# A change to a kernel

A Trainium2 kernel in Tile. Each change is traced through the code before it is run; then its result is given, and at the end why.

## The reference

~~~python
import numpy as np
def setup_inputs():
    batch, heads, seq, dim = 8, 12, 512, 64
    return {
        "Q": np.random.randn(batch, heads, seq, dim).astype(np.float32),
        "K": np.random.randn(batch, heads, seq, dim).astype(np.float32),
        "V": np.random.randn(batch, heads, seq, dim).astype(np.float32),
    }
def reference(Q: np.ndarray, K: np.ndarray, V: np.ndarray) -> np.ndarray:
    Q_feat = np.maximum(0, Q)
    K_feat = np.maximum(0, K)
    KV = np.einsum('bhkd,bhkv->bhdv', K_feat, V)
    K_sum = np.sum(K_feat, axis=2)
    numerator = np.einsum('bhqd,bhdv->bhqv', Q_feat, KV)
    denominator = np.einsum('bhqd,bhd->bhq', Q_feat, K_sum)
    return (numerator / (denominator[:, :, :, None] + 1e-10)).astype(np.float32)
import numpy as _np_drawn
_drawn = setup_inputs
def setup_inputs():
    _np_drawn.random.seed(103631162)
    return _drawn()
~~~

## The kernel

This version passes the check below.

~~~python
from concourse import mybir
import concourse.bass as bass
import concourse.tile as tile
def kernel_body(
    tc: tile.TileContext,
    Q: bass.AP,
    K: bass.AP,
    V: bass.AP,
    out: bass.AP,
):
    nc = tc.nc
    tc.close()
    tc.compile()
    B, H, S, D = Q.shape
    assert D == 64
    P = 128
    D1, D4 = D + 1, D + 4
    R = S * 4 // P
    RQ = 2 * R
    U = RQ // 2
    NO = B * H // 8
    assert NO * 8 == B * H and R == 16
    RING = 6
    NOUT = 9
    FETCH = 128
    RUNS = (1,) * 11
    HEAD = 4
    fp32 = mybir.dt.float32
    bf16 = mybir.dt.bfloat16
    Act = mybir.ActivationFunctionType
    Alu = mybir.AluOpType
    PE, PL, VE, AC, SP = nc.tensor, nc.gpsimd, nc.vector, nc.scalar, nc.sync
    def view(X):
        return X.rearrange("b h s d -> (b h s d)").rearrange("(n p f) -> n p f", p=P, f=RQ * D)
    Qr, Kr, Vr, Or = view(Q), view(K), view(V), view(out)
    def sb(name, shape, dt):
        return nc.alloc_sbuf_tensor(name, shape, dt)[:]
    handles = []
    def sems(*names):
        new = [nc.alloc_semaphore(n) for n in names]
        handles.extend(new)
        return new
    ident = sb("ident", [P, P], bf16)
    ident32 = sb("ident32", [P, P], fp32)
    mask_k = sb("mask_k", [P, 2], fp32)
    mask_v = sb("mask_v", [P, 2], fp32)
    mask_h = sb("mask_h", [P, 8, 2], fp32)
    k_all = sb("k_all", [P, RING, RQ, D], bf16)
    v_all = sb("v_all", [P, RING, RQ, D], bf16)
    q_all = sb("q_all", [P, RING + 1, U * P], bf16)
    o_sb = [sb(f"o_sb{i}", [P, RQ, D], fp32) for i in range(NOUT)]
    k8, v8 = o_sb[0], o_sb[1]
    q_sb = sb("q_sb", [P, U, P], bf16)
    qt_sb = sb("qt_sb", [P, U, P], bf16)
    kf = [sb(f"kf{i}", [P, R, 2, D], bf16) for i in range(2)]
    vo = [sb(f"vo{i}", [P, R, 2, D4], bf16) for i in range(2)]
    kvd = sb("kvd", [P, 8, 2 * D1], bf16)
    ot = sb("ot", [P, U, 8, 16], fp32)
    own = sb("own", [P, U, 8, 2], fp32)
    den = sb("den", [P, RQ], fp32)
    rec = [sb(f"rec{i}", [P, RQ], fp32) for i in range(2)]
    ps_kv = nc.alloc_psum_tensor("ps_kv", [P, 2, 512], fp32)[:]
    ps_q = [nc.alloc_psum_tensor(f"ps_q{i}", [P, 512], fp32)[:] for i in range(2)]
    ps_o = [nc.alloc_psum_tensor(f"ps_o{i}", [P, 1024], fp32)[:] for i in range(2)]
    ps_den = ps_q[1][:, 0:256].rearrange("p (u h c) -> p u h c", u=U, h=8)
    ID, STG, PR0, PR1, DEN, NRM0, NRM1, DV = sems(
        "id", "stg", "pr0", "pr1", "den", "nrm0", "nrm1", "dv")
    VC, KVD, OT = sems("vc", "kvd", "ot")
    CQ0, CQ1, CK0, CK1, CB0, CB1, CD, CO0, CO1 = sems(
        "cq0", "cq1", "ck0", "ck1", "cb0", "cb1", "cd", "co0", "co1")
    landed = {}
    ALL, LAST, FIN = sems("all", "last", "fin")
    stored = [sems(f"st{o}")[0] if o + NOUT < NO else ALL if o < NO - 2 else LAST for o in range(NO)]
    def land(name):
        landed[name], = sems(name)
        return landed[name]
    def at_line(eng):
        eng.addr_align(FETCH, offset=0, max_nops=0)
    def hold(eng):
        eng.wait_ge(ALL, 16 * (NOUT - 2))
        eng.wait_ge(LAST, 32)
        eng.sem_inc(FIN, 1)
    SP.dma_start(out=k8.rearrange("p r d -> p (r d)"), in_=Kr[0]).then_inc(land("k0"), 16)
    AC.dma_start(out=v8.rearrange("p r d -> p (r d)"), in_=Vr[0]).then_inc(land("v0"), 16)
    for eng in (PL, AC, VE):
        at_line(eng)
    PL.dma_start(out=q_all[:, RING], in_=Qr[0], single_packet=True).then_inc(land("q0"), 16)
    run_of = {0: 0}
    def slot(o):
        return (o - 1) % RING if o > 0 else RING
    def load(o, n):
        last, to = o + n - 1 - RING, slot(o)
        for X, tile_, c, freed in ((Kr, k_all, "k", [PR1]), (Vr, v_all, "v", [VC, PR1]), (Qr, q_all, "q", [STG])):
            if last > 0:
                for s in freed:
                    PL.wait_ge(s, last + 1)
            t = tile_ if c == "q" else tile_.rearrange("p n r d -> p n (r d)")
            PL.dma_start(out=t[:, to:to + n], in_=X[o:o + n].rearrange("n p f -> p n f"),
                         single_packet=True).then_inc(land(f"{c}{o}"), 16)
        for i in range(o, o + n):
            run_of[i] = o
    def store(eng, o):
        eng.wait_ge(NRM1, o + 2)
        kw = {"single_packet": True} if eng is PL else {}
        eng.dma_start(out=Or[o], in_=o_sb[(o + 2) % NOUT].rearrange("p r d -> p (r d)"), **kw).then_inc(stored[o], 16)
    PL.memset(ident, 0.0).then_inc(ID, 1)
    PL.wait_ge(ID, 1)
    PL.affine_select(out=ident, in_=ident, compare_op=Alu.not_equal, fill=1.0, base=0,
                     pattern=[[-1, P]], channel_multiplier=1).then_inc(ID, 1)
    o, done = 1, 0
    for n in RUNS:
        while done < o + n - 1 - RING - HEAD + 1:
            store(PL, done)
            done += 1
        load(o, n)
        o += n
    assert o == NO
    for i in range(done, NO - 2):
        store(PL, i)
    hold(PL)
    for i in range(NO - 2, NO):
        store(SP, i)
    seen = set()
    def arrived(eng, c, o):
        s = landed[f"{c}{run_of[o]}"]
        if (eng.engine, s.num) not in seen:
            seen.add((eng.engine, s.num))
            eng.wait_ge(s, 16)
    def back(j):
        for v in range(8):
            t = PE.transpose(ps_o[j][:, P * v:P * v + P], ot[:, 8 * j + v].rearrange("p h c -> p (h c)"), ident32)
        t.then_inc((CB0, CB1)[j], 1)
    def turn(i):
        PE.wait_ge(STG, i)
        for j in range(2):
            if j:
                PE.wait_ge(DEN, i)
            dst = ps_q[j].bitcast(bf16).rearrange("p (u f) -> p u f", u=U // 2)
            for u in range(U // 2):
                t = PE.transpose(dst[:, u], q_sb[:, j * (U // 2) + u], ident)
            t.then_inc((CQ0, CQ1)[j], 1)
        for g in range(2):
            if g == 0:
                PE.wait_ge(VC, i)
            PE.wait_ge((PR0, PR1)[g], i)
            for r in range(R):
                for half in range(2):
                    rows = slice(64 * half, 64 * half + 64)
                    t = PE.matmul(ps_kv[:, half, 0:2 * (D + 2)].rearrange("p (t d) -> p t d", t=2),
                                  kf[g][rows, r].rearrange("p s d -> p (s d)"), vo[g][rows, r, :, 1:D4 - 1],
                                  start=(g == 0 and r == 0), stop=(g == 1 and r == R - 1), skip_group_check=True)
            t.then_inc((CK0, CK1)[g], 1)
        PE.wait_ge(OT, i)
        back(0)
        back(1)
        PE.wait_ge(KVD, i)
        for u in range(U):
            t = PE.matmul(ps_den[:, u], qt_sb[:, u], kvd[:, :, 0:2 * D1:2 * D1 - 1],
                          start=True, stop=True, skip_group_check=True)
        t.then_inc(CD, 1)
        q = qt_sb.rearrange("p u (h c) -> p u h c", h=8)
        for j in range(2):
            PE.wait_ge((NRM0, NRM1)[j], i)
            ps = ps_o[j].rearrange("p (h u c) -> p h u c", h=4, u=U)
            for h in range(4):
                t = PE.matmul(ps[:, h], kvd[:, 4 * j + h, 1:2 * D + 1], q[:, :, 4 * j + h, :],
                              start=True, stop=True, skip_group_check=True)
            t.then_inc((CO0, CO1)[j], 1)
    with nc.Fori(1, NO + 1, engines=bass.OrderedEngineSet([PE.engine]), head_slot={PE.engine: 0}) as i:
        turn(i)
    PE.wait_ge(OT, NO + 1)
    back(0)
    back(1)
    hold(PE)
    def v_rows(o, g):
        rows = slice(R * g, R * g + R)
        return v_all[:, slot(o), rows] if o > 0 else v8[:, rows]
    def k_rows(o, g):
        rows = slice(R * g, R * g + R)
        return k_all[:, slot(o), rows] if o > 0 else k8[:, rows]
    def v_scalar(o):
        arrived(AC, "v", o)
        if o == 0:
            AC.wait_ge(ID, 4)
        AC.activation(vo[0][:, :, 1, 2:D + 2], v_rows(o, 0), Act.Copy, scale=mask_v[:, 1:2]).then_inc(VC, 1)
    v_scalar(0)
    for o in range(NO):
        for j in range(2):
            AC.wait_ge((CQ0, CQ1)[j], o + 1)
            AC.activation(qt_sb[:, j * (U // 2):(j + 1) * (U // 2)],
                          ps_q[j].bitcast(bf16).rearrange("p (u f) -> p u f", u=U // 2), Act.Relu)
        AC.wait_ge(CK1, o + 1)
        for s in range(2):
            for c in range(2):
                t = AC.copy(
                    kvd[64 * c:64 * c + 64, s::2, c * D1:c * D1 + D1].rearrange("p (g t) d -> p g t d", t=2),
                    ps_kv[64 * s:64 * s + 64, :, 0:2 * (D + 2)].rearrange(
                        "p g (t d) -> p g t d", t=2)[:, :, :, c:c + D1])
        t.then_inc(KVD, 1)
        if o + 1 < NO:
            v_scalar(o + 1)
        for j in range(2):
            AC.wait_ge((CO0, CO1)[j], o + 1)
            t = AC.copy(ot[:, :, 4 * j:4 * j + 4],
                        ps_o[j].rearrange("p (h u c) -> p u h c", h=4, u=U))
        t.then_inc(OT, 1)
    hold(AC)
    def prep(o, g):
        arrived(VE, "k", o)
        for s in range(2):
            VE.tensor_scalar(kf[g][:, :, s, :], k_rows(o, g), scalar1=0.0,
                             scalar2=mask_k[:, s:s + 1], op0=Alu.max, op1=Alu.mult)
        arrived(VE, "v", o)
        for t in range(1 + g):
            x = VE.tensor_scalar(vo[g][:, :, t, 2:D + 2], v_rows(o, g), scalar1=mask_v[:, t:t + 1],
                                 scalar2=None, op0=Alu.mult)
        x.then_inc((PR0, PR1)[g], 1)
    def stage(o):
        arrived(VE, "q", o)
        VE.tensor_copy(q_sb.rearrange("p u f -> p (u f)"), q_all[:, slot(o)]).then_inc(STG, 1)
    def norm(o):
        dst = o_sb[(o + 2) % NOUT]
        if o >= NOUT:
            VE.wait_ge(stored[o - NOUT], 16)
        VE.wait_ge(DV, 2 * o + 2 + DV0)
        if o == NOUT - 1:
            VE.wait_ge(VC, 1)
        for j in range(2):
            rs = slice(R * j, R * j + R)
            VE.wait_ge((CB0, CB1)[j], o + 2)
            VE.tensor_tensor(dst[:, rs], ps_o[j].rearrange("p (r d) -> p r d", d=D),
                             rec[o % 2][:, rs].unsqueeze(2).to_broadcast([P, R, D]),
                             op=Alu.mult).then_inc((NRM0, NRM1)[j], 1)
    def denominators(o):
        VE.wait_ge(CD, o + 1)
        VE.scalar_tensor_tensor(
            own.rearrange("p u h c -> p u (h c)"), ps_den.rearrange("p u h c -> p u (h c)"), 1e-10,
            mask_h.rearrange("p h c -> p (h c)").unsqueeze(1).to_broadcast([P, U, 16]),
            op0=Alu.add, op1=Alu.mult).then_inc(DEN, 1)
        VE.wait_ge(DEN, o + 2)
        VE.tensor_reduce(out=den.rearrange("p (u c) -> p u c", c=2), in_=own.rearrange("p u h c -> p u c h"),
                         op=Alu.add, axis=mybir.AxisListType.X).then_inc(DV, 1)
        VE.wait_ge(DV, 2 * o + 1 + DV0)
        VE.reciprocal(rec[o % 2], den).then_inc(DV, 1)
    for t in range(2):
        VE.memset(mask_v[:, t:t + 1], 0.0)
    VE.memset(kvd.rearrange("p h d -> p (h d)").bitcast(fp32), 0.0)
    VE.memset(ot.rearrange("p u h c -> p (u h c)"), 0.0).then_inc(OT, 1)
    ones = [vo[g][:, :, :, 1:D4 - 1][:, :, :, 0:D + 2:D1] for g in range(2)]
    VE.memset(ones[0], 0.0)
    VE.memset(ones[1], 0.0).then_inc(DV, 1)
    VE.wait_ge(DV, 1)
    for t in range(2):
        for half in range(2):
            b = 64 * half + 32 * t
            VE.memset(mask_v[b:b + 32, t:t + 1], 1.0)
            for g in range(2):
                VE.memset(ones[g][b:b + 32, :, t], 1.0)
    VE.wait_ge(ID, 2)
    VE.tensor_copy(ident32, ident).then_inc(ID, 1)
    VE.wait_ge(ID, 3)
    for c in range(2):
        VE.tensor_reduce(out=mask_h[:, :, c], in_=ident32.rearrange("p (h b) -> p h b", h=8),
                         op=Alu.add, axis=mybir.AxisListType.X)
    VE.tensor_reduce(out=mask_k, in_=ident32.rearrange("p (t s b) -> p s t b", t=4, s=2),
                     op=Alu.add, axis=mybir.AxisListType.XY).then_inc(ID, 1)
    DV0 = 1
    VE.wait_ge(ID, 4)
    for s in (DEN, NRM0, NRM1):
        VE.sem_inc(s, 1)
    prep(0, 0)
    prep(0, 1)
    stage(0)
    for o in range(NO):
        if o + 1 < NO:
            VE.wait_ge(CK0, o + 1)
            prep(o + 1, 0)
            stage(o + 1)
        if o > 0:
            norm(o - 1)
        denominators(o)
        if o + 1 < NO:
            prep(o + 1, 1)
    norm(NO - 1)
    hold(VE)
    SP.wait_ge(FIN, 4)
    used = sorted(s.num for s in handles)
    assert used == list(range(used[0], used[-1] + 1))
    SP.sem_clear(range(used[0], used[-1] + 1))
_INS = ['Q', 'K', 'V']
_OUTS = [((8, 12, 512, 64), 'float32')]
def kernel(**inputs):
    import numpy as _np
    import concourse.bacc as _bacc
    import concourse.tile as _tile
    from concourse import mybir as _mybir
    from concourse.bass_utils import run_bass_kernel_spmd as _run
    nc = _bacc.Bacc("TRN2", target_bir_lowering=False, num_devices=1)
    arrays, args = {}, []
    for name in _INS:
        a = _np.ascontiguousarray(inputs[name])
        if a.dtype.kind in "iu":
            a = a.astype(_np.int64)
        arrays[f"in_{name}_dram"] = a
        args.append(nc.dram_tensor(f"in_{name}_dram", a.shape, _mybir.dt.from_np(a.dtype), kind="ExternalInput").ap())
    for i, (shape, dtype) in enumerate(_OUTS):
        dt = _mybir.dt.from_np(_np.dtype(dtype))
        args.append(nc.dram_tensor(f"out_{i}_dram", shape, dt, kind="ExternalOutput").ap())
    with _tile.TileContext(nc) as tc:
        kernel_body(tc, *args)
    r = _run(nc, [arrays], core_ids=[0])
    got = tuple(r.results[0][f"out_{i}_dram"] for i in range(len(_OUTS)))
    return got[0]
~~~

## The check

Each version is built for the chip and then run in the instruction-level simulator with its race detector on. The run must end, and the outputs must be finite and agree with the reference within bounds. A version can fail by a data race, a semaphore race, a deadlock, NaN or inf, wrong values, a read of memory that it has not written, or a refusal by the build. The simulator fills memory that was never written with NaN and refuses most reads of bytes that still belong to an earlier tile. Tile gives a tile its slot at its first write; tiles of one tag take their slots in the order in which the code first writes them, while other ready work may be reordered; a deadlock over slots is found when the kernel is built.

## Change 1, to the kernel above

~~~diff
--- before.py
+++ after.py
@@ -9,6 +9,7 @@
     out: bass.AP,
 ):
     nc = tc.nc
+    nc.tensor.addr_align(256, offset=0, max_nops=0)
     tc.close()
     tc.compile()
     B, H, S, D = Q.shape
@@ -21,10 +22,9 @@
     NO = B * H // 8
     assert NO * 8 == B * H and R == 16
     RING = 6
-    NOUT = 9
-    FETCH = 128
-    RUNS = (1,) * 11
-    HEAD = 4
+    NOUT = 11
+    RUNS = (1, 1, 2, 2, 2, 1, 1, 1)
+    HEAD = 5
     fp32 = mybir.dt.float32
     bf16 = mybir.dt.bfloat16
     Act = mybir.ActivationFunctionType
@@ -53,7 +53,8 @@
     q_sb = sb("q_sb", [P, U, P], bf16)
     qt_sb = sb("qt_sb", [P, U, P], bf16)
     kf = [sb(f"kf{i}", [P, R, 2, D], bf16) for i in range(2)]
-    vo = [sb(f"vo{i}", [P, R, 2, D4], bf16) for i in range(2)]
+    vo_all = sb("vo", [P, 2, R, 2, D4], bf16)
+    vo = [vo_all[:, i] for i in range(2)]
     kvd = sb("kvd", [P, 8, 2 * D1], bf16)
     ot = sb("ot", [P, U, 8, 16], fp32)
     own = sb("own", [P, U, 8, 2], fp32)
@@ -74,16 +75,12 @@
     def land(name):
         landed[name], = sems(name)
         return landed[name]
-    def at_line(eng):
-        eng.addr_align(FETCH, offset=0, max_nops=0)
     def hold(eng):
         eng.wait_ge(ALL, 16 * (NOUT - 2))
         eng.wait_ge(LAST, 32)
         eng.sem_inc(FIN, 1)
     SP.dma_start(out=k8.rearrange("p r d -> p (r d)"), in_=Kr[0]).then_inc(land("k0"), 16)
     AC.dma_start(out=v8.rearrange("p r d -> p (r d)"), in_=Vr[0]).then_inc(land("v0"), 16)
-    for eng in (PL, AC, VE):
-        at_line(eng)
     PL.dma_start(out=q_all[:, RING], in_=Qr[0], single_packet=True).then_inc(land("q0"), 16)
     run_of = {0: 0}
     def slot(o):
@@ -166,11 +163,8 @@
                 t = PE.matmul(ps[:, h], kvd[:, 4 * j + h, 1:2 * D + 1], q[:, :, 4 * j + h, :],
                               start=True, stop=True, skip_group_check=True)
             t.then_inc((CO0, CO1)[j], 1)
-    with nc.Fori(1, NO + 1, engines=bass.OrderedEngineSet([PE.engine]), head_slot={PE.engine: 0}) as i:
+    with PE.Fori(1, NO + 2) as i:
         turn(i)
-    PE.wait_ge(OT, NO + 1)
-    back(0)
-    back(1)
     hold(PE)
     def v_rows(o, g):
         rows = slice(R * g, R * g + R)
@@ -181,7 +175,7 @@
     def v_scalar(o):
         arrived(AC, "v", o)
         if o == 0:
-            AC.wait_ge(ID, 4)
+            AC.wait_ge(ID, 5)
         AC.activation(vo[0][:, :, 1, 2:D + 2], v_rows(o, 0), Act.Copy, scale=mask_v[:, 1:2]).then_inc(VC, 1)
     v_scalar(0)
     for o in range(NO):
@@ -204,6 +198,10 @@
             t = AC.copy(ot[:, :, 4 * j:4 * j + 4],
                         ps_o[j].rearrange("p (h u c) -> p u h c", h=4, u=U))
         t.then_inc(OT, 1)
+    AC.wait_ge(KVD, NO)
+    AC.wait_ge(VC, NO)
+    AC.sem_inc(KVD, 1)
+    AC.sem_inc(VC, 1)
     hold(AC)
     def prep(o, g):
         arrived(VE, "k", o)
@@ -212,6 +210,8 @@
                              scalar2=mask_k[:, s:s + 1], op0=Alu.max, op1=Alu.mult)
         arrived(VE, "v", o)
         for t in range(1 + g):
+            if t and o:
+                VE.wait_ge(DV, 2 * o + DV0)
             x = VE.tensor_scalar(vo[g][:, :, t, 2:D + 2], v_rows(o, g), scalar1=mask_v[:, t:t + 1],
                                  scalar2=None, op0=Alu.mult)
         x.then_inc((PR0, PR1)[g], 1)
@@ -222,7 +222,8 @@
         dst = o_sb[(o + 2) % NOUT]
         if o >= NOUT:
             VE.wait_ge(stored[o - NOUT], 16)
-        VE.wait_ge(DV, 2 * o + 2 + DV0)
+        if o == NO - 1:
+            VE.wait_ge(DV, 2 * o + 2 + DV0)
         if o == NOUT - 1:
             VE.wait_ge(VC, 1)
         for j in range(2):
@@ -242,32 +243,22 @@
                          op=Alu.add, axis=mybir.AxisListType.X).then_inc(DV, 1)
         VE.wait_ge(DV, 2 * o + 1 + DV0)
         VE.reciprocal(rec[o % 2], den).then_inc(DV, 1)
-    for t in range(2):
-        VE.memset(mask_v[:, t:t + 1], 0.0)
-    VE.memset(kvd.rearrange("p h d -> p (h d)").bitcast(fp32), 0.0)
+    VE.memset(kvd.rearrange("p h d -> p (h d)").bitcast(fp32), 0.0).then_inc(DEN, 1)
     VE.memset(ot.rearrange("p u h c -> p (u h c)"), 0.0).then_inc(OT, 1)
-    ones = [vo[g][:, :, :, 1:D4 - 1][:, :, :, 0:D + 2:D1] for g in range(2)]
-    VE.memset(ones[0], 0.0)
-    VE.memset(ones[1], 0.0).then_inc(DV, 1)
-    VE.wait_ge(DV, 1)
-    for t in range(2):
-        for half in range(2):
-            b = 64 * half + 32 * t
-            VE.memset(mask_v[b:b + 32, t:t + 1], 1.0)
-            for g in range(2):
-                VE.memset(ones[g][b:b + 32, :, t], 1.0)
     VE.wait_ge(ID, 2)
     VE.tensor_copy(ident32, ident).then_inc(ID, 1)
     VE.wait_ge(ID, 3)
-    for c in range(2):
-        VE.tensor_reduce(out=mask_h[:, :, c], in_=ident32.rearrange("p (h b) -> p h b", h=8),
-                         op=Alu.add, axis=mybir.AxisListType.X)
+    VE.tensor_reduce(out=mask_v, in_=ident32.rearrange("p (a t b) -> p t a b", a=2, t=2),
+                     op=Alu.add, axis=mybir.AxisListType.XY).then_inc(ID, 1)
     VE.tensor_reduce(out=mask_k, in_=ident32.rearrange("p (t s b) -> p s t b", t=4, s=2),
-                     op=Alu.add, axis=mybir.AxisListType.XY).then_inc(ID, 1)
-    DV0 = 1
+                     op=Alu.add, axis=mybir.AxisListType.XY).then_inc(NRM0, 1)
+    VE.tensor_reduce(out=mask_h, in_=ident32.rearrange("p (h b) -> p h b", h=8).unsqueeze(2).to_broadcast([P, 8, 2, 16]),
+                     op=Alu.add, axis=mybir.AxisListType.X).then_inc(NRM1, 1)
     VE.wait_ge(ID, 4)
-    for s in (DEN, NRM0, NRM1):
-        VE.sem_inc(s, 1)
+    VE.tensor_copy(vo_all.rearrange("p g r t d -> p (g r) t d")[:, :, :, 1:D4 - 1][:, :, :, 0:D + 2:D1],
+                   mask_v.unsqueeze(1).unsqueeze(3).to_broadcast([P, 2 * R, 2, 2])).then_inc(ID, 1)
+    DV0 = 0
+    VE.wait_ge(ID, 5)
     prep(0, 0)
     prep(0, 1)
     stage(0)
@@ -281,8 +272,12 @@
         denominators(o)
         if o + 1 < NO:
             prep(o + 1, 1)
+    for s in (STG, PR0, PR1):
+        VE.wait_ge(s, NO)
+        VE.sem_inc(s, 1)
     norm(NO - 1)
     hold(VE)
+    SP.wait_ge(CO1, NO + 1)
     SP.wait_ge(FIN, 4)
     used = sorted(s.num for s in handles)
     assert used == list(range(used[0], used[-1] + 1))
~~~

### Trace

1. The hunks in order.
 - `nc.tensor.addr_align(256, ...)` is added before `tc.close()`.
 - `NOUT` 9→11, `RUNS` gains runs of two, `HEAD` 4→5; `o_sb`, `stored`, ring loads and store order follow.
 - `vo` becomes two views of `vo_all`.
 - The PL, AC and VE alignments are removed.
 - The PE loop becomes `PE.Fori(1, NO + 2)`, and the trailing `wait_ge(OT, NO + 1)`, `back(0)`, `back(1)` go.
 - `v_scalar(0)` waits `ID` 5.
 - AC adds one to `KVD` and `VC` at the end; VE adds one to `STG`, `PR0`, `PR1`.
 - The `DV` wait moves from `norm` into `prep`.
 - Mask and ones setup is rebuilt, `DV0` 1→0, and `DEN`, `NRM0`, `NRM1` get their first count from instructions.
 - SP waits `CO1` at `NO + 1`.

2. Space. `NO` = 96/8 = 12. Bytes per partition: `k_all` 24576, `v_all` 24576, `q_all` 28672, `o_sb` 11·8192 = 90112, `q_sb` and `qt_sb` 8192, `kf` 8192, `vo_all` 2·16·2·68·2 = 8704, `kvd` 2080, `ot` 8192, `own` 1024, `den` 128, `rec` 256, identities 768, masks 80. The sum is 205552. The Trainium skill gives about 208 KiB usable on trn2, leaving about 7,300. It fits.

3. Loads. `RUNS` sums to 11, so `o` ends at 12 and the assert holds. Runs start at 1, 2, 3, 5, 7, 9, 10, 11 with slots 0; 1; 2-3; 4-5; 0-1; 2; 3; 4, so no run wraps. Does the pair at 7 overwrite unread data? `last` = 7+2-1-6 = 2, so it waits for `PR1`, `VC` and `STG` at 3; orders 1 and 2, the former owners, are consumed by then. At 9, 10 and 11 `last` is 3, 4, 5, the owners of slots 2, 3, 4. For the pair at 5 `last` is 0 and the slots are fresh. `run_of[4] = 3` makes `arrived` use the pair's one semaphore, at 16. Casting stays on the GpSimd queue. Row counts per engine rise from 8 to 16, below the 64 descriptors of a packet if each row is one descriptor; the splitting inside the builder is not printed.

4. Stores. `o + NOUT < NO` holds only for order 0; orders 1 to 9 use `ALL`, nine stores, and `hold` asks 16·9 = 144. Orders 10 and 11 give `LAST` 32. The loop bound first exceeds zero at `o` = 11: 11+1-1-6-5+1 = 1, so `store(PL, 0)` precedes load 11. It needs `NRM1` 2, from `norm(0)`, which needs only early orders. No cycle. `norm(11)` writes slot 13 % 11 = 2, `norm(0)`'s buffer, and waits `stored[0]`.

5. Reuse of `k8` and `v8`. `norm(9)` writes `o_sb[0]`; its readers are VE instructions in `prep(0, 0)` and `prep(0, 1)`, and VE has since waited on its own later increments, first `VE.wait_ge(DEN, o + 2)` in `denominators(0)`. `norm(10)` writes `o_sb[1]`, which AC read in `v_scalar(0)`; `if o == NOUT - 1` is order 10 and waits `VC` 1. Both overwrites are ordered.

6. The extra PE trip, i = 13, with every wait counted. `STG`: 12 stages plus one. `DEN`: one from the `kvd` memset plus 12. `VC`, `KVD`: 12 plus AC's increment each. `PR0`, `PR1`: 12 plus VE's each. `OT`: one memset plus 12. `NRM0`, `NRM1`: one from setup plus `norm(0..10)` make 12, and `norm(11)` supplies the 13th. Does that last one close a cycle? `norm(11)` waits `CB0` and `CB1` at 13, raised by `back(0)` and `back(1)`, which stand before the `NRM` waits in `turn`. VE raises `STG`, `PR0`, `PR1` before entering `norm(11)`, and AC raises `VC`, `KVD` before `hold(AC)`. The trip proceeds.

7. Does trip 13 collide in PSUM? `ps_q[0]` and `ps_kv` were last read by AC for order 11, before the `KVD` 12 that PE waited for in trip 12. `ps_q[1]` was last read by `denominators(11)`, before `DEN` 13. `back` overwrites `ps_o` after `OT` 13, hence after AC's copies. The final matmuls into `ps_o[j]` wait for `NRM` 13, after VE has read that tensor. The dummy denominators land in `ps_q[1]`, which nobody reads then. Inputs `q_sb`, `kf`, `vo`, `qt_sb`, `kvd` hold old finite data without a remaining writer. Real outputs are untouched.

8. Semaphore additions. VE and AC wait for 12 on each semaphore before adding one, so the sequencer's increment cannot overtake an engine's. At the end PE's `FIN` increment is a sequencer act and could precede the last matmul. `SP.wait_ge(CO1, NO + 1)` covers this: the skill says matmuls complete in program order, so PE's earlier `CO0`, `CD`, `CB`, `CK`, `CQ` increments are done too. The clear is ordered.

9. The moved `DV` wait. `norm(o)` reads `rec[o % 2]`, produced at `DV` 2o+2. Between `denominators(o)` and `norm(o)` VE runs `prep(o+1, 1)`, whose `t` = 1 part waits `DV` ≥ 2(o+1) = 2o+2. For `o` = 0 that is 2 in `prep(1,1)`; for 10 it is 22 in `prep(11,1)`; for 11 there is no following prep, and `if o == NO - 1` waits 24. `denominators` waits 2o+1 with `DV0` = 0, matching its reduce. The skill's warning that DRAIN does not protect a same-engine read-after-write is met by waits.

10. Masks. `mask_v` sums identity columns 64a+32t+b, hence 1 where (p // 32) % 2 == t, the value of the old memsets. `mask_h` reduces 16 columns with a repeated axis of two, still [P, 8, 2]. The ones copy goes to columns 1 and 66 of each 68-wide row, shape [P, 32, 2, 2], with `mask_v` broadcast over rows and the pair: the old ones pattern. `prep` and AC write only columns 2 to 65. All patterns have three free dims; fp32 to bf16 is an ordinary copying cast.

11. Setup ordering. `ID` runs 1, 2 (PL), 3 copy, 4 `mask_v`, 5 ones. The ones copy waits 4. `mask_k` and `mask_h` carry `NRM` increments instead; does `prep(0,0)` read `mask_k` too early? `VE.wait_ge(ID, 5)` awaits an instruction issued after both reduces, and VectorE is strict FIFO. AC waits 5 before `mask_v`. PE reads `ident32` only after `STG` 1, later on VE. `DEN` 1, `NRM0` 1 and `NRM1` 1 each have a single writer.

12. Builder calls. The alignment only positions instructions; its behaviour before `tc.close()`, and the definition of `PE.Fori`, are not printed. The trip range 1..13 is what the counts require.

13. Weighing. No ordering or value fault emerged. The riskiest access is `norm` reading `rec` without its own wait, closed by `VE.wait_ge(DV, 2 * o + DV0)` in `prep`; next is trip 13's hand-off, closed by `NRM` 13 following `CB` 13. The remaining doubt is the unseen builder calls. A pass is expected.

Verdict before the run: it passes the check (chance of passing: 88 in 100).

### Result

The version passed the check. It also gave the right result on a Trainium2 chip.

## Why change 1 passed

A near version failed with a semaphore race:

~~~text
SemaphoreRace: SP (I-777) clears semaphore 117:cd from 13 to 0 but is not ordered after these increments of it, which may then land after it:
  PE (I-282) (incremented it to 13)
~~~

From that version to this one:

~~~diff
--- before.py
+++ after.py
@@ -23,5 +23,5 @@
     assert NO * 8 == B * H and R == 16
     RING = 6
-    NOUT = 9
+    NOUT = 11
     RUNS = (1, 1, 2, 2, 2, 1, 1, 1)
     HEAD = 5
@@ -211,4 +211,6 @@
         arrived(VE, "v", o)
         for t in range(1 + g):
+            if t and o:
+                VE.wait_ge(DV, 2 * o + DV0)
             x = VE.tensor_scalar(vo[g][:, :, t, 2:D + 2], v_rows(o, g), scalar1=mask_v[:, t:t + 1],
                                  scalar2=None, op0=Alu.mult)
@@ -221,5 +223,6 @@
         if o >= NOUT:
             VE.wait_ge(stored[o - NOUT], 16)
-        VE.wait_ge(DV, 2 * o + 2 + DV0)
+        if o == NO - 1:
+            VE.wait_ge(DV, 2 * o + 2 + DV0)
         if o == NOUT - 1:
             VE.wait_ge(VC, 1)
@@ -241,5 +244,5 @@
         VE.wait_ge(DV, 2 * o + 1 + DV0)
         VE.reciprocal(rec[o % 2], den).then_inc(DV, 1)
-    VE.memset(kvd.rearrange("p h d -> p (h d)").bitcast(fp32), 0.0)
+    VE.memset(kvd.rearrange("p h d -> p (h d)").bitcast(fp32), 0.0).then_inc(DEN, 1)
     VE.memset(ot.rearrange("p u h c -> p (u h c)"), 0.0).then_inc(OT, 1)
     VE.wait_ge(ID, 2)
@@ -249,7 +252,7 @@
                      op=Alu.add, axis=mybir.AxisListType.XY).then_inc(ID, 1)
     VE.tensor_reduce(out=mask_k, in_=ident32.rearrange("p (t s b) -> p s t b", t=4, s=2),
-                     op=Alu.add, axis=mybir.AxisListType.XY)
+                     op=Alu.add, axis=mybir.AxisListType.XY).then_inc(NRM0, 1)
     VE.tensor_reduce(out=mask_h, in_=ident32.rearrange("p (h b) -> p h b", h=8).unsqueeze(2).to_broadcast([P, 8, 2, 16]),
-                     op=Alu.add, axis=mybir.AxisListType.X)
+                     op=Alu.add, axis=mybir.AxisListType.X).then_inc(NRM1, 1)
     VE.wait_ge(ID, 4)
     VE.tensor_copy(vo_all.rearrange("p g r t d -> p (g r) t d")[:, :, :, 1:D4 - 1][:, :, :, 0:D + 2:D1],
@@ -257,6 +260,4 @@
     DV0 = 0
     VE.wait_ge(ID, 5)
-    for s in (DEN, NRM0, NRM1):
-        VE.sem_inc(s, 1)
     prep(0, 0)
     prep(0, 1)
@@ -277,4 +278,5 @@
     norm(NO - 1)
     hold(VE)
+    SP.wait_ge(CO1, NO + 1)
     SP.wait_ge(FIN, 4)
     used = sorted(s.num for s in handles)
~~~

The weak spot is the teardown. `with PE.Fori(1, NO + 2) as i:` runs a thirteenth full `turn`. `CQ0`, `CQ1`, `CK0`, `CK1`, `CD`, `CO0` and `CO1` then reach 13, while AC and VE wait on them only up to 12. `CB0` and `CB1` at 13 are still awaited by `norm(11)`, and the `CQ` and `CK` increments precede them in PE order. `CD`, `CO0` and `CO1` come after.

PE's arrival at `FIN` does not cover those three. `eng.sem_inc(FIN, 1)` runs on the sequencer, and the Trainium skill's PSUM page says the sequencer waits only until earlier instructions are dispatched. The near version had only `SP.wait_ge(FIN, 4)` between SP's stores and the clear, and its message names that gap: SP (I-777) clears `cd` from 13, unordered after PE (I-282). `CO0` and `CO1` were likely exposed too; the message does not name them.

`SP.wait_ge(CO1, NO + 1)` closes it. The increment sits on the last matmul, and the same page says matmuls complete in program order, so all earlier PE increments have landed. The original kernel needed no such line: its loop stopped at 12, AC awaited `CO1` 12, and `norm(11)` awaited the last `back`.

The trace in hindsight. The forecast was right, and step 8 decided it: it saw that `FIN` could precede the last matmul and named the closing line. Step 13 nevertheless called `norm` reading `rec` the riskiest access, while the near version broke at the clear.

Step 10 is false in "All patterns have three free dims": the `mask_v` and `mask_k` outputs have one, and the `mask_h` output has two.

Step 12 rested on the unprinted `PE.Fori` and alignment call. The build accepted both, and the near message's `cd` at 13 supports thirteen trips. Step 3's descriptor count was a guess about the unseen split; the pass shows only that the paired loads work.

To carry over. When a loop gains a trip whose results nobody consumes, check that each semaphore it raises is awaited at its new last value before it is cleared, or that a later increment on the same engine, known to land after it, is awaited. A sequencer increment after the loop, with no wait that covers the last matmul and no drain before it on that engine, does not show that the last matmul finished.
